# A change to a kernel

A Trainium2 kernel in raw Bass. Each change is traced through the code before it is run; then its result is given, and at the end why.

## The inputs

From the reference program:

~~~python
D_MODEL = 1024
BATCH = 1
SEQ = 128
DEPTH = 2
DEC_BATCH = 1
DEC_SEQ = 256
PAST_LEN = 128
GRID_W = 64
A_HEADS = 4
A_DH = 64
A_DV = 128
B_HEADS = 8
B_DH = 64
NA_ROWS = 8
NA_COLS = 16
C_HEADS = 4
C_DK = 64
C_DV = 128
RET_CHUNK = 128
N_BRANCH = 3
N_EXPERTS = 16
EXPERT_FF = 1024
EC_FACTOR = 2
ROPE_BASE = 10000.0
EPS = 1e-6
Q_BLOCK = 128
NEG_INF = -1e30
A_QK = A_HEADS * 2 * A_DH
A_V = A_HEADS * A_DV
B_W = B_HEADS * B_DH
C_QK = C_HEADS * C_DK
C_V = C_HEADS * C_DV
D_IN = 2 * A_QK + A_V + 3 * B_W + 2 * C_QK + 2 * C_V + N_BRANCH * D_MODEL
kernel_name = 'hybrid_diffusion_trunk_step'
~~~

The reference program's inputs, by name, type and shape:

~~~text
x_prompt: float32 [1, 128, 1024]
x_sample: float32 [1, 256, 1024]
cache_a_k: float32 [1, 2, 128, 4, 2, 64]
cache_a_v: float32 [1, 2, 128, 4, 128]
cache_b_k: float32 [1, 2, 128, 8, 64]
cache_b_v: float32 [1, 2, 128, 8, 64]
state_c_fwd: float32 [1, 2, 4, 64, 128]
state_c_bwd: float32 [1, 2, 4, 64, 128]
c: float32 [1, 1024]
c_ctx: float32 [1024]
w_mod: float32 [2, 1024, 6144]
b_mod: float32 [2, 6144]
norm_mix: float32 [2, 1024]
norm_ffn: float32 [2, 1024]
w_in: float32 [2, 1024, 7680]
diff_lambda: float32 [2, 4, 64]
diff_norm: float32 [2, 512]
na_rpb: float32 [2, 8, 15, 31]
ret_decay: float32 [2, 2, 4]
ret_norm: float32 [2, 512]
w_proj_a: float32 [2, 512, 1024]
w_proj_b: float32 [2, 512, 1024]
w_proj_c: float32 [2, 512, 1024]
w_out: float32 [2, 1024, 1024]
w_router: float32 [2, 1024, 16]
w_exp_gate: float32 [2, 16, 1024, 1024]
w_exp_up: float32 [2, 16, 1024, 1024]
w_exp_down: float32 [2, 16, 1024, 1024]
norm_final: float32 [1024]
~~~

## The kernel

This version passes the check below. Parts that the changes do not touch are left out, as marked.

~~~python
import math
from contextlib import ExitStack
import numpy as np
import concourse.bass as bass
from concourse import mybir
F32 = mybir.dt.float32
ALU = mybir.AluOpType
ACT = mybir.ActivationFunctionType
AX_X = mybir.AxisListType.X
P = 128
D = 1024
KD = D // P
NBLK = 3
T = NBLK * P
CTX = slice(0, P)
LAT = slice(P, T)
DEPTH = 2
GRID_W = 64
# ... lines 19 to 22 left out
NE = 16
CAP_CTX = 2 * P // NE
CAP_LAT = 2 * (T - P) // NE
HALF = P // 2
QUAD = 4
QUADS = NE // QUAD
SLOTS = 32
ROWS = CAP_LAT + CAP_CTX
# ... lines 31 to 33 left out
SLAB = 512
RING = 4
EXPERT_SLABS = 6
# ... lines 37 to 43 stand in the diff
CONST_AT = {}
_at = 0
for _name, _width in (("ident", P), ("ones", P), ("eps", 1), ("one", 1), ("slot", SLOTS), ("gather_experts", NE),
# ... lines 47 to 56 left out
TOKENS = T // 2
# ... lines 58 to 93 left out
    layer = np.zeros((DEPTH, 2), np.float32)
    for l in range(DEPTH):
        lam_init = 0.8 - 0.6 * math.exp(-0.3 * l)
        layer[l] = lam_init, 1.0 - lam_init
    return t, layer
def build(nc, x_in, cvec, cache_kT, cache_v, state_in_dram, w_mod, layer_vectors, layer_scalars,
# ... lines 100 to 104 left out
    with ctx:
# ... lines 106 to 223 left out
        hidT = square_mem[:, T:T + SLAB].rearrange("p (q h s) -> p q h s", q=4, h=2)
        last_hidT = act.rearrange("p (q h s) -> p q h s", q=4, h=2)
        out_lat = [kc_cols[:, half * SLAB:(half + 1) * SLAB] for half in range(2)]
        out_ctx = [flat(q_decay), flat(in_decay)]
# ... lines 228 to 233 left out
        LAT_ROWS, CTX_ROWS = slice(0, NE), slice(32, 32 + NE)
        psum = ctx.enter_context(nc.psum_tensor("psum", [P, 8, SLAB], F32))
        Z = [0, 1]
        S = [2, 3]
        TR = [4, 7]
# ... lines 239 to 245 stand in the diff
        def sem(name, per_layer=0):
            s = ctx.enter_context(nc.semaphore(name))
            counts.append((s, per_layer))
            return s
        counts = []
        def from_layer(layer):
            def at(s, n):
                return layer * [k for other, k in counts if other is s][0] + n
            return at
        slab_in = [sem(f"slab_in{i}") for i in range(RING)]
        slab_rest = [sem(f"slab_rest{i}") for i in range(RING)]
        spare_in = sem("spare_in", 64)
# ... lines 258 to 264 stand in the diff
        head_in = sem("head_in")
        const_in_sb = sem("const_in_sb")
# ... lines 267 to 371 left out
        pick_ready = sem("pick_ready", QUADS)
        pick_g_ready = sem("pick_g_ready", QUADS)
        xg_full = sem("xg_full", 4 * QUADS)
        xg_act = sem("xg_act", 2 * QUADS)
        xg_dve = sem("xg_dve", 2 * QUADS)
        ht_full = sem("ht_full", NE)
        ht_read = sem("ht_read", NE)
        pgT_full = sem("pgT_full", QUADS)
        pgT_read = sem("pgT_read", QUADS)
        gate_h = sem("gate_h", 2 * NE)
        up_h = sem("up_h", 2 * NE)
# ... lines 383 to 390 stand in the diff
        def chain(eng, s):
# ... lines 392 to 398 left out
        def transpose(out, in_):
            n = in_.shape[0]
            return M.matmul(out, in_, ident[0:n, 0:n], start=True, stop=True, is_transpose=True)
        UNITS = 12
        A_STEPS = UNITS + 2
        Z_FIRST = 11
        Z_GROUPS = ([(0, j, "T") for j in range(4)] + [(1, j, "T") for j in range(4)]
                    + [(2, j, "rows") for j in range(NBLK)]
                    + [(3, j, "T") for j in range(4)] + [(4, j, "T") for j in range(4)]
# ... lines 408 to 415 stand in the diff
        CHAIN = [[(0, 10), (1, 0), (1, 2)], [(1, 10), (1, 11)]]
        START_FILL = [[("mod", 0, 0), ("modT", 0, 0), ("mod", 0, 2), ("modT", 0, 2), ("mod", 0, 1), ("modT", 0, 1), ("mod", 0, 3), ("modT", 0, 3)],
                      [("mod", 1, 1), ("mod", 1, 3), ("modT", 1, 1), ("modT", 1, 3)]]
# ... lines 419 to 442 left out
        FILL = [x for l in range(DEPTH) for x in START_FILL[l] + [("z", l, g) for g in range(Z_FIRST)]
                + [y for step in A_FILL[l] + B_FILL[l] for y in step] + CHAIN_FILL[l]]
        def f_of(kind, l, i):
# ... lines 446 to 452 stand in the diff
            return (S if FILL[f] in START_FILL[0] + START_FILL[1] else Z)[f % 2]
# ... lines 454 to 460 left out
        def mod_rows(l, j):
            chain = CHAIN[0] + CHAIN[1]
            if (l, j) in chain:
                u = [m.index((l, j)) for m in CHAIN if (l, j) in m][0]
                return act if u == CHAIN_MODS - 1 else xgT[:, u * SLAB:(u + 1) * SLAB]
            if j in START_MODS[l]:
                u = START_MODS[l].index(j) % 2
                return probsT.rearrange("p a b t -> p (a b t)")[:, u * SLAB:(u + 1) * SLAB]
# ... lines 469 to 475 stand in the diff
                 for l in range(DEPTH)]
        def landed(l, n):
            before = sum(len([m for m in range(len(SLABS[k])) if m % RING == n % RING]) for k in range(l))
            return 16 * (before + n // RING + 1)
        def slab_source(l, n):
            kind, j = SLABS[l][n]
            w = [w_pa, w_pb, w_pc][j] if kind == "branch" else {"mod": w_mod, "w_in": w_in, "w_out": w_out}[kind]
            return w[l] if kind == "branch" else w[l, j]
        def slab_into(l, n):
            if SLABS[l][n][0] == "branch":
                return ring[:, n % RING].rearrange("p k n -> p (k n)").rearrange("p (k n) -> p k n", k=4)
# ... lines 487 to 493 stand in the diff
            return [dense_1, dense_2, wide_1, ring_slab(r[0]), dense_0, ring_slab(r[1]), ring_slab(r[2]), ring_slab(r[3]), wide_0]
        BUFFERS = [expert_buffers(l) for l in range(DEPTH)]
# ... lines 496 to 502 stand in the diff
                        + [hid] + [const[:, CONST_HEAD + n * SLAB:CONST_HEAD + (n + 1) * SLAB] for n in range(3)])
        def expert_landed(l, i):
# ... lines 505 to 517 stand in the diff
            if k in DVE_MODULATES:
                eng.wait_ge(h_dve, at(h_dve, DVE_MODULATES.index(k) + 1))
# ... lines 520 to 540 left out
        def wait_slab_free(eng, l, n):
            at = from_layer(l)
            kind, j = SLABS[l][n]
            if kind == "mod":
                eng.wait_ge(z_full, f_of("mod", l, j) + 1)
# ... lines 546 to 559 left out
        with nc.Block() as block:
            @block.sync
            def _(sp):
                def load_half(layer, n, part):
                    to, of = slab_into(layer, n), slab_source(layer, n)
                    half = to.shape[1] // 2
                    rows = slice(half * part, half * (part + 1))
                    sp.dma_start(to[:, rows], of[:, rows]).then_inc((slab_in, slab_rest)[part][n % RING], 16)
                def load_slab(layer, n):
                    load_half(layer, n, 0)
                    load_half(layer, n, 1)
# ... lines 571 to 581 left out
                for layer in range(DEPTH):
                    at = from_layer(layer)
                    def load_expert(i):
                        e, s = IN_PLACES[i]
                        w = (w_gate, w_up, w_down)[s // 2]
                        sp.dma_start(BUFFERS[layer][i % EXPERT_BUFFERS], w[layer, e, s % 2]).then_inc(expert_in[i % EXPERT_BUFFERS], 16)
                    def load_spare():
                        e, s = EXPERT_ORDER[SPARE]
                        cols = w_up[layer, e, s % 2].rearrange("p k n -> p (k n)")
# ... lines 591 to 594 left out
                        for to in (kc_cols, decay_cols, hid, const[:, CONST_HEAD:CONST_HEAD + 3 * SLAB]):
                            width = to.shape[1]
# ... lines 597 to 607 stand in the diff
                            sp.wait_ge(c_done, at(c_done, HEADS_C))
# ... lines 609 to 620 left out
                        else:
                            wait_slab_free(sp, layer, SLABS[layer].index(FREED_LAST[(3, 5, 6, 7).index(i)]))
                    after_first = len(FIRST_SLABS[layer])
                    early_at = SLABS[layer].index(("w_in", 13))
                    for n in range(after_first if layer == 0 else 0, len(SLABS[layer])):
                        if n == (after_first + 1 if layer == 0 else RING):
# ... lines 627 to 629 left out
                            else:
                                sp.wait_ge(chunk_ready, layer)
                                sp.wait_ge(sc_full, layer * KD * QUADS)
# ... lines 633 to 645 left out
                            wait_slab_free(sp, layer, n - RING)
# ... lines 647 to 653 stand in the diff
                    buffer_free(0)
# ... lines 655 to 662 left out
                    sp.dma_start(BUFFERS[layer][QUARTER][:, 3:4], quarter_w[:, 3:4]).then_inc(quarter_in, 16)
                    e, s = IN_PLACES[SPLIT]
                    w = (w_gate, w_up, w_down)[s // 2][layer, e, s % 2]
                    sp.dma_start(BUFFERS[layer][SPLIT][:, 0:2], w[:, 0:2]).then_inc(split_in, 16)
                    buffer_free(SPLIT)
# ... lines 668 to 674 stand in the diff
                        elif i < EXPERT_BUFFERS:
                            buffer_free(i)
# ... lines 677 to 683 stand in the diff
                for n in range(KD // 2):
# ... lines 685 to 690 left out
            def _(pool):
# ... lines 692 to 701 left out
                for layer in range(DEPTH):
# ... lines 703 to 710 left out
                    for b in bias:
                        rows = b.rearrange("p h (r c) -> p (h r) c", c=GRID_W)
                        G.tensor_tensor(rows, rows, c_("window").unsqueeze(1).to_broadcast([P, 32, GRID_W]), ALU.add).then_inc(bias_ready, 1)
                    count = 0
                    def combine(out, a, b, op, of=None):
                        nonlocal count
                        if of:
                            pool.wait_ge(combined, at(combined, of))
# ... lines 719 to 796 left out
                    for rows in out_ctx:
                        G.memset(rows, 0.0).then_inc(ctx_zero, 1)
                    add_squares(layer + 1, 0)
            @block.tensor
            def _(pe):
                def norm_part(bank, mixer, k, of_layer=None):
                    l = layer if of_layer is None else of_layer
                    added = ADDED[l, mixer]
                    pe.wait_ge(sq_ready, from_layer(l)(sq_ready, mixer * KD + k + 1))
                    M.matmul(psum[:, bank, 0:T], ones, squared[k % 4], start=k == added and k < KD - 1, stop=k == KD - 1).then_inc(sq_summed, 1)
# ... lines 807 to 819 left out
                for layer in range(DEPTH):
# ... lines 821 to 835 left out
                    def mod_slab(l, j, halves=(0, 1)):
# ... lines 837 to 845 left out
                        bank = bank_free(f)
# ... lines 847 to 853 left out
                    def mod_transposed(l, j):
                        f = f_of("modT", l, j)
                        same_bank = filler_bank(f) == filler_bank(f - 1)
                        pe.wait_ge(z_read, max(f_of("mod", l, j) + 1, f if same_bank else f - 1))
# ... lines 858 to 860 left out
                    def z_first_half(g):
                        n = SLABS[layer].index(("w_in", 0))
                        if g == 0:
                            first_half_here(n)
                        for k in range(KD // 2):
                            if g == 0:
                                chunk_ready_wait(pe, layer, k)
                            M.matmul(psum[:, filler_bank(f_of("z", layer, g)), 0:T], ring[:, n % RING, k, g * P:(g + 1) * P], hT[:, k, :],
                                     start=k == 0, stop=False)
                    def z_group(l, g):
# ... lines 871 to 875 left out
                        bank = bank_free(f)
                        cols = slice(j * P, (j + 1) * P)
# ... lines 878 to 888 left out
                    def a_norm(l, t):
                        f = f_of("norm", l, t)
                        pe.wait_ge(a_sq, at(a_sq, t + 1))
                        M.matmul(psum[:, bank_free(f), 0:T], ones, square[:, t % 2, :], start=True, stop=True).then_inc(z_full, 1)
                    def fill(step):
                        for kind, l, i in step:
                            {"mod": mod_slab, "modT": mod_transposed, "z": z_group, "norm": a_norm}[kind](l, i)
                    if layer == 0:
# ... lines 897 to 900 left out
                        fill(START_FILL[0][5:6])
                        z_first_half(1)
                        fill(START_FILL[0][6:7])
                        z_first_half(2)
                        fill(START_FILL[0][7:8])
# ... lines 906 to 915 stand in the diff
                    pe.wait_ge(rope_done, at(rope_done, 8))
                    pe.wait_ge(values_in, at(values_in, 16))
                    def scores(n):
# ... lines 919 to 925 left out
                        for i, part in halves:
                            cols, keys = (slice(0, P), CTX) if b == 0 else (slice(0, 2 * P), LAT)
# ... lines 928 to 1065 left out
                    def pair_product(kind, bank, side, weights, tokens):
                        cols = slice(side * TOKENS, (side + 1) * TOKENS)
                        chunks = tokens.shape[1]
# ... lines 1069 to 1136 left out
                    def out_product(kind, u, which):
# ... lines 1138 to 1143 left out
                        bank, side, w, tokens = {1: (a, 0, weights(0, 0), merged_quarter(0, 0)), 2: (b, 0, weights(1, 0), merged_quarter(0, 1)),
# ... lines 1145 to 1195 left out
                    def x_transposed(n):
                        b, half = divmod(n, 2)
# ... lines 1198 to 1232 left out
                    def gather(quad):
# ... lines 1234 to 1240 left out
                        for half in range(2):
                            chunks = range(4 * half, 4 * half + 4)
                            for k in chunks:
                                for b in (1, 2):
                                    last = M.matmul(psum[:, XG[half], (k % 4) * P:(k % 4 + 1) * P], x_rows[:, b, k * P:(k + 1) * P],
                                                    pick[:, b].rearrange("p e s -> p (e s)"), start=b == 1, stop=b == 2)
                            last.then_inc(xg_full, 1)
                            for k in chunks:
# ... lines 1249 to 1258 stand in the diff
                            else:
                                i = IN_PLACES.index((expert, s))
                                w = BUFFERS[layer][i % EXPERT_BUFFERS]
                                pe.wait_ge(expert_in[i % EXPERT_BUFFERS], expert_landed(layer, i))
                                if i == SPLIT:
                                    pe.wait_ge(split_in, at(split_in, 16))
                                if i == QUARTER:
                                    pe.wait_ge(quarter_in, at(quarter_in, 16))
                            if expert % QUAD == 0 and s < 2:
                                pe.wait_ge(xg_act, at(xg_act, 2 * (expert // QUAD) + s + 1))
                                pe.wait_ge(xg_dve, at(xg_dve, 2 * (expert // QUAD) + s + 1))
                            for kk in range(KD // 2):
                                k = (s % 2) * (KD // 2) + kk
                                for half in range(2):
                                    last = M.matmul(psum[HALF * half:HALF * (half + 1), bank, :], lhsT(k),
                                                    SPARE_BLOCKS[2 * kk + half] if spare else w[:, kk, half * SLAB:(half + 1) * SLAB], start=k == 0, stop=k == KD - 1)
                            last.then_inc(signal, 1)
# ... lines 1276 to 1280 left out
                    def gate_product(expert):
                        if expert >= 1:
                            pe.wait_ge(silu_ready, at(silu_ready, expert))
                        product(expert, 0, S[0], gate_h, gathered_chunk(expert))
                    def up_product(expert):
                        if expert >= 1:
                            pe.wait_ge(hid_ready, at(hid_ready, expert))
                        else:
                            pe.wait_ge(z_read, ALL_FILLERS[layer])
                        product(expert, 2, S[1], up_h, gathered_chunk(expert))
                    def hidden_transposed(expert):
                        pe.wait_ge(hid_ready, at(hid_ready, expert + 1))
                        if expert >= 1:
                            pe.wait_ge(ht_read, at(ht_read, expert))
                        for q in range(4):
                            last = transpose(psum[:, TR[0], q * P:(q + 1) * P], hid[:, q * P:(q + 1) * P])
                        last.then_inc(ht_full, 1)
                    def down_product(expert):
                        pe.wait_ge(ht_read, at(ht_read, expert + 1))
# ... lines 1300 to 1320 stand in the diff
                            pe.wait_ge(sc_read, at(sc_read, KD * quad))
# ... lines 1322 to 1338 stand in the diff
                            M.matmul(psum[:, SC[n % 4], CTX], out_ctx[n // 4][:, cols], pick_gT[:, CTX], start=True, stop=True)
                            M.matmul(psum[:, SC[n % 4], LAT], out_lat[n // 4][:, cols], pick_gT[:, LAT], start=True, stop=True).then_inc(sc_full, 1)
                    gather(0)
# ... lines 1342 to 1365 stand in the diff
                link = chain(sc, act_link)
                def copy_first(kind, u, layer):
                    at = from_layer(layer)
                    sc.wait_ge(pair_full[kind], at(pair_full[kind], 7 * u + 1))
                    if u >= 1:
# ... lines 1371 to 1380 stand in the diff
                            sc.wait_ge(w_read, at(w_read, k + 1))
                        elif layer:
                            sc.wait_ge(sc_read, at(sc_read, 0) - KD + k + 1)
                        if k >= 4:
                            sc.wait_ge(sq_added, added_by(layer, mixer) + max(2, k - 3))
                        elif first or layer:
                            sc.wait_ge(sq_summed, summed_by(layer, mixer))
                        A_.activation(squared[k % 4], xT[:, OUT_ORDER[k] if mixer else k, :], ACT.Square).then_inc(sq_ready, 1)
# ... lines 1389 to 1394 left out
                for layer in range(DEPTH):
# ... lines 1396 to 1409 left out
                    def read_mod(l, j):
# ... lines 1411 to 1416 left out
                        A_.activation(mod_rows(l, j), psum[:, filler_bank(f), :], ACT.Copy).then_inc(z_read, 1)
                    def read_modT(l, j):
                        f = f_of("modT", l, j)
                        sc.wait_ge(z_full, f + 1)
                        A_.activation(mod_parts(j).rearrange("p (c q g) -> p c q g", c=4, q=4),
                                      psum[:, filler_bank(f), :].rearrange("p (c q w) -> p c q w", c=4, q=4)[:, :, :, 0:2],
                                      ACT.Copy).then_inc(z_read, 1)
                    def read_z(l, g):
# ... lines 1425 to 1427 left out
                        if kind == "rows":
                            mixer = {2: 0, 5: 1, 7: 2}[slab]
                            A_.activation(v_rows[:, mixer, j, :], psum[:, filler_bank(f), :], ACT.Copy).then_inc(z_read, 1)
                        else:
                            chunk = {0: AQ, 1: AK, 3: BQ, 4: BK, 6: CQ, 8: CG}[slab] + j
                            s = SCALE if chunk in (CK, CK + 1) else 1.0
                            A_.activation(zT[:, chunk, :], psum[:, filler_bank(f), 0:T], ACT.Copy, scale=s).then_inc(z_read, 1)
# ... lines 1435 to 1515 left out
                    def read_o(n):
                        mixer, u = divmod(n, UNITS)
                        if u % NBLK == NBLK - 1:
                            c = u // NBLK
                            sc.wait_ge(o_full, at(o_full, n + 1))
                            A_.activation(zT[:, (AQ, BQ)[mixer] + c, :], psum[:, O[c % 2], 0:T], ACT.Copy).then_inc(o_read, 1)
# ... lines 1522 to 1551 left out
                    A_.activation(ctx_state.rearrange("p d c e -> p (d c e)"), psum[:, TR[0], :], ACT.Copy).then_inc(st_ev, 1)
# ... lines 1553 to 1555 left out
                    def inverse_norm(h):
# ... lines 1557 to 1560 left out
                        A_.activation(c_rs[:, h % 2, :], psum[:, TR[1], 0:T], ACT.Ln, scale=1.0 / P, bias=c_("eps")).then_inc(crs, 1)
# ... lines 1562 to 1565 left out
                    def head_read(h):
# ... lines 1567 to 1572 left out
                        A_.activation(c_raw[:, h % 2, :], psum[:, O[h % 2], 0:T], ACT.Copy).then_inc(co_read, 1)
# ... lines 1574 to 1601 left out
                    A_.activation(rs_columns, psum[:, TR[0], 0:6], ACT.Copy).then_inc(rs_col_read, 1)
# ... lines 1603 to 1623 left out
                    def silu(expert):
                        sc.wait_ge(gate_h, at(gate_h, 2 * expert + 2))
                        if expert >= 1:
                            sc.wait_ge(hid_ready, at(hid_ready, expert))
                        A_.activation(act, psum[:, S[0], :], ACT.Silu).then_inc(silu_ready, 1)
# ... lines 1629 to 1663 stand in the diff
                link(A_.activation(rs[:], psum[:, TR[0], 0:T], ACT.Ln, scale=1.0 / D, bias=c_("eps")))
                A_.activation(rs[:], rs[:], ACT.Exp, scale=-0.5).then_inc(rs_ready, 1)
            @block.vector
            def _(dve):
                then = chain(dve, dve_link)
                def finish_mods(l, first, last):
                    dve.wait_ge(vec_in, 16)
                    dve.wait_ge(z_read, f_of("modT", l, last) + 1)
                    cols = slice(4 * first, 4 * (last + 1))
                    n = 4 * (last + 1 - first)
                    of = mod_columns[:, 32 * first:32 * (last + 1)].rearrange("p (c q g) -> p c g q", q=4, g=2)
# ... lines 1675 to 1677 left out
                def finish_first(l, part):
                    finish_mods(l, part, part)
                    finish_mods(l, 2 + part, 2 + part)
                    finish_scale(l, scale_mix_all, slice(8 + 4 * part, 12 + 4 * part), slice(48 + 4 * part, 52 + 4 * part),
                                 slice(4 * part, 4 * part + 4)).then_inc(mod1_ready, 1)
# ... lines 1683 to 1688 left out
                for layer in range(DEPTH):
# ... lines 1690 to 1809 left out
                    for kind, (b, d) in enumerate(((0, 0), (0, 1), (1, 0), (2, 1))):
                        rows = psum[:, S[b // 2], (b % 2) * 2 * P:(b % 2 + 1) * 2 * P].rearrange("p (h e) -> p h e", h=4)
# ... lines 1812 to 1934 left out
                    V.tensor_tensor(tmp[:, 1, LAT], psum[:, TR[1], LAT], rs[:, LAT], ALU.mult).then_inc(lgT_read, 1)
# ... lines 1936 to 1948 left out
                    for r in range(CAP_LAT // 8):
                        rows = slice(0, CTX_ROWS.stop) if r < CAP_CTX // 8 else LAT_ROWS
                        then(V.max(best[rows], left[rows, 0:2 * P]))
                        then(V.match_replace(left[rows, 0:2 * P], best[rows], left[rows, 0:2 * P], -1.0))
                    rows = slice(0, CTX_ROWS.stop)
                    then(V.tensor_scalar(chosen[rows, 0:2 * P], left[rows, 0:2 * P], 0.0, None, ALU.is_lt))
                    then(V.tensor_tensor_scan(place[rows, 0:2 * P], chosen[rows, 0:2 * P], chosen[rows, 0:2 * P], 0.0, ALU.add, ALU.max))
                    V.tensor_tensor(place[rows, 0:2 * P], place[rows, 0:2 * P], chosen[rows, 0:2 * P], ALU.mult).then_inc(slots_ready, 1)
                    dve.wait_ge(slots_tr, at(slots_tr, 1))
                    V.tensor_copy(slot_of[:, 0], psum[:, TR[1], 0:NE]).then_inc(slots_ev, 1)
                    V.tensor_copy(slot_of[:, 1:NBLK], psum[:, TR[0], NE:NBLK * NE].rearrange("p (b e) -> p b e", b=NBLK - 1)).then_inc(slots_ev, 1)
# ... lines 1960 to 1980 left out
                    def gated(expert):
                        dve.wait_ge(silu_ready, at(silu_ready, expert + 1))
                        dve.wait_ge(up_h, at(up_h, 2 * expert + 2))
# ... lines 1984 to 1991 stand in the diff
                                                              in1=xT[:, n, cols], op0=ALU.mult, op1=ALU.add)
                            last.then_inc(sc_read, 1)
# ... lines 1994 to 2000 stand in the diff
                        if e == 1:
# ... lines 2002 to 2005 left out
                        if nth == 1:
                            dve.wait_ge(pgT_full, at(pgT_full, quad + 1))
# ... lines 2008 to 2018 stand in the diff
                            dve.wait_ge(ctx_zero, at(ctx_zero, 2))
# ... lines 2020 to 2033 stand in the diff
                dve.wait_ge(rs_ready, 2 * DEPTH + 1)
# ... lines 2035 to 2044 left out
def kernel(**inputs):
# ... lines 2046 to 2069 left out
    def slabs(w, n):
        d, rows, cols = w.shape
        return w.reshape(d, rows // P, P, n, cols // n).transpose(0, 3, 2, 1, 4)
    def expert_slabs(w):
# ... lines 2074 to 2081 stand in the diff
        return columns.reshape(DEPTH, 2, P, KD, SLAB)
    feeds = [
        ("x", x.reshape(T, KD, P).transpose(2, 1, 0)),
# ... lines 2085 to 2121 left out
~~~

## The check

Each version is built for the chip and then run in the instruction-level simulator with its race detector on. The run must end, and the outputs must be finite and agree with the reference within bounds. A version can fail by a data race, a semaphore race, a deadlock, NaN or inf, wrong values, a read of memory that it has not written, or a refusal by the build. The simulator fills memory that was never written with NaN and refuses most reads of bytes that still belong to an earlier tile. The race detector takes semaphore waits and drains, with what follows from them, as order. Queue order serves between TensorE's matmuls and transposes, except in the row-tile case below; on another engine it does not order a compute instruction's write after an earlier compute instruction's read, whatever the distance. It also counts as data races, when nothing orders them, two engines on one PSUM bank and 32-partition quadrant, reads included; two matmuls from different row tiles of one tiling mode into one bank and quadrant; and two Pool instructions in which different Q7 cores both read or both write the same 16 partitions, the cores being counted from each operand's start partition. A wait on an engine's compute instruction covers its earlier compute instructions. Most reads of SBUF or PSUM bytes last written under another tensor's name are refused, padding included.

## Change 1, to the kernel above

~~~diff
--- before.py
+++ after.py
@@ -37,7 +37,7 @@
 EXPERT_BUFFERS = 9
 CHAIN_MODS = 3
 ADDED = {(0, 0): 4, (0, 1): 7, (1, 0): 4, (1, 1): 7, (2, 0): 4}
-BEGUN = (4, 2)
+BEGUN = (4, 4)
 GAIN_BY_ACT = (6, 7)
 DVE_MODULATES = (3, 6, 7)
 DENSE = 3 * KD * SLAB + 1552
@@ -239,7 +239,8 @@
         O = [5, 6]
         X_BANKS = S + Z + O
         XG = [Z[0], Z[1], O[0], O[1]]
-        LAST_BANKS = [S[1], TR[0]]
+        def last_psum(expert, part):
+            return psum[:, {NE - 2: (TR[1], S[0]), NE - 1: (S[1], TR[0])}[expert][part], 0:SLAB // 2]
         SC = [Z[0], Z[1], O[0], O[1]]
         def pair_banks(kind, u):
             return S + Z if (kind, u) == ("gate", PAIRS + 1) else {"gate": S + O, "branch": TR + Z}[kind]
@@ -258,7 +259,8 @@
         split_in = sem("split_in", 16)
         quarter_in = sem("quarter_in", 16)
         expert_in = [sem(f"expert_in{i}") for i in range(EXPERT_BUFFERS)]
-        last_rest = [sem(f"last_rest{i}", 16) for i in range(2)]
+        last_rest = [sem(f"last_rest{i}", 16) for i in range(4)]
+        last_end = sem("last_end", 16)
         chain_in = [sem(f"chain_in{i}") for i in range(CHAIN_MODS)]
         rows_in = sem("rows_in")
         x_loaded = sem("x_loaded")
@@ -383,8 +385,8 @@
         silu_ready = sem("silu_ready", NE)
         hid_ready = sem("hid_ready", NE)
         down_full = sem("down_full", 2 * NE)
-        down_act = sem("down_act", NE + 1)
-        down_dve = sem("down_dve", NE + 1)
+        down_act = sem("down_act", NE + 2)
+        down_dve = sem("down_dve", NE + 2)
         sc_full = sem("sc_full", KD * QUADS)
         sc_read = sem("sc_read", KD * QUADS)
         V, A_, G, M = nc.vector, nc.scalar, nc.gpsimd, nc.tensor
@@ -408,8 +410,10 @@
                     + [(5, j, "rows") for j in range(NBLK)]
                     + [(6, j, "T") for j in range(4)] + [(7, j, "rows") for j in range(NBLK)]
                     + [(8, j, "T") for j in range(4)])
+        LAST_PARTS = [(NE - 2, 0), (NE - 1, 0), (NE - 2, 1), (NE - 1, 1)]
         EXPERT_ORDER = ([(0, s) for s in range(4)]
-                        + [x for e in range(NE) for x in [(e + 1, s) for s in range(4) if e + 1 < NE] + [(e, 4), (e, 5)]])
+                        + [x for e in range(NE - 2) for x in [(e + 1, s) for s in range(4)] + [(e, 4), (e, 5)]]
+                        + [(NE - 1, s) for s in range(4)] + [(e, 4 + part) for e, part in LAST_PARTS])
         assert len(EXPERT_ORDER) == NE * EXPERT_SLABS
         START_MODS = [[0, 2, 1, 3], [1, 3]]
         DENSE_MODS = [[4, 5, 6, 7, 8, 9, 11], [4, 5, 6, 7, 8, 9]]
@@ -446,7 +450,7 @@
             return FILL.index((kind, l, i))
         DENSE_FILLERS = [f_of("mod", l, 10) for l in range(DEPTH)]
         def filler_bank(f):
-            if FILL[f] in (("z", 0, 2), ("z", 0, 3)):
+            if FILL[f] in [("z", l, g) for l in range(DEPTH) for g in (2, 3)]:
                 return O[FILL[f][2] - 2]
             if FILL[f] in CHAIN_FILL[0][EARLY_CHAIN[0]:]:
                 return S[1]
@@ -469,7 +473,7 @@
             return (square, tmp)[DENSE_MODS[l].index(j) % 2].rearrange("p u t -> p (u t)")[:, 0:SLAB]
         def mod_parts(j):
             return mod_columns[:, 32 * j:32 * j + 32]
-        FIRST_SLABS = [[("mod", 0), ("mod", 2), ("mod", 1), ("w_in", 0), ("mod", 3)], [("mod", 1), ("mod", 3), ("w_in", 0)]]
+        FIRST_SLABS = [[("mod", 0), ("mod", 2), ("mod", 1), ("w_in", 0), ("mod", 3)], [("mod", 1), ("w_in", 0), ("mod", 3)]]
         SLABS = [FIRST_SLABS[l] + [("w_in", j) for j in range(1, 6)] + [("mod", j) for j in DENSE_MODS[l][0:MODS_IN_A]]
                  + [("w_in", 6), ("w_in", 7), ("mod", DENSE_MODS[l][3]), ("mod", DENSE_MODS[l][4]), ("w_in", 8)] + [("mod", j) for j in DENSE_MODS[l][5:]]
                  + [x for b in range(3) for x in (("w_in", 9 + 2 * b), ("branch", b), ("w_in", 10 + 2 * b))] + [("w_out", 0), ("w_out", 1)]
@@ -487,7 +491,7 @@
             return ring[:, n % RING]
         def ring_of(l, slab):
             return SLABS[l].index(slab) % RING
-        FREED_LAST = [("w_in", 14), ("branch", 2), ("w_out", 0), ("w_out", 1)]
+        FREED_LAST = [("branch", 2), ("w_in", 14), ("w_out", 0), ("w_out", 1)]
         def expert_buffers(l):
             r = [ring_of(l, x) for x in FREED_LAST]
             assert sorted(r) == list(range(RING))
@@ -496,7 +500,7 @@
         def ring_position(l, r):
             return (3, 5, 6, 7)[[ring_of(l, x) for x in FREED_LAST].index(r)]
         SPLIT, QUARTER = 7, 8
-        CHAIN_AT = [3, 4, 5, 6, 7, 8]
+        CHAIN_AT = [5, 4, 3]
         IN_PLACES = [x for i, x in enumerate(EXPERT_ORDER) if i != SPARE]
         OF_BUFFER = [len([i for i in range(len(IN_PLACES)) if i % EXPERT_BUFFERS == b]) for b in range(EXPERT_BUFFERS)]
         SPARE_BLOCKS = ([kc_cols[:, n * SLAB:(n + 1) * SLAB] for n in range(2)] + [decay_cols[:, n * SLAB:(n + 1) * SLAB] for n in range(2)]
@@ -505,13 +509,15 @@
             return 16 * (l * OF_BUFFER[i % EXPERT_BUFFERS] + i // EXPERT_BUFFERS + 1)
         def last_in_buffer(b):
             return max(i for i in range(len(IN_PLACES)) if i % EXPERT_BUFFERS == b)
-        LAST_DOWN = ((NE - 1, 4), (NE - 1, 5))
-        assert EXPERT_ORDER[-2:] == list(LAST_DOWN)
+        FIRST_LAST = len(IN_PLACES) - len(LAST_PARTS)
+        assert IN_PLACES[FIRST_LAST:] == [(e, 4 + part) for e, part in LAST_PARTS]
         def whole_slab(x):
             return x.rearrange("p k n -> p (k n)").rearrange("p (k n) -> p k n", k=KD)
         def expert_used(l, i):
             e, s = IN_PLACES[i]
             signal = (gate_h, up_h, down_full)[s // 2]
+            if i >= FIRST_LAST:
+                return signal, from_layer(l)(signal, 2 * (NE - 2) + i - FIRST_LAST + 1)
             return signal, from_layer(l)(signal, 2 * e + s % 2 + 1)
         def chunk_ready_wait(eng, l, k):
             at = from_layer(l)
@@ -597,11 +603,14 @@
                             sp.dma_start(to, cols[:, at_block:at_block + width]).then_inc(spare_in, 16)
                             at_block += width
                     def load_last(i):
-                        part = i - (len(IN_PLACES) - 2)
-                        for half in range(2):
-                            rows = slice(half * KD // 2, (half + 1) * KD // 2)
-                            signal = (expert_in[i % EXPERT_BUFFERS], last_rest[part])[half]
-                            sp.dma_start(whole_slab(BUFFERS[layer][i % EXPERT_BUFFERS])[:, rows], whole_slab(w_down[layer, NE - 1, part])[:, rows]).then_inc(signal, 16)
+                        e, part = LAST_PARTS[i - FIRST_LAST]
+                        to, of = whole_slab(BUFFERS[layer][i % EXPERT_BUFFERS]), whole_slab(w_down[layer, e, part])
+                        sp.dma_start(to[:, 0:4], of[:, 0:4]).then_inc(expert_in[i % EXPERT_BUFFERS], 16)
+                        if i + 1 < len(IN_PLACES):
+                            sp.dma_start(to[:, 4:KD], of[:, 4:KD]).then_inc(last_rest[i - FIRST_LAST], 16)
+                        else:
+                            sp.dma_start(to[:, 4:6], of[:, 4:6]).then_inc(last_rest[i - FIRST_LAST], 16)
+                            sp.dma_start(to[:, 6:KD], of[:, 6:KD]).then_inc(last_end, 16)
                     EARLY = 3
                     def buffer_free(i):
                         if i < EARLY:
@@ -647,7 +656,12 @@
                         else:
                             signal, count = expert_used(layer - 1, last_in_buffer(ring_position(layer - 1, n % RING)))
                             sp.wait_ge(signal, count)
-                        load_slab(layer, n)
+                        if layer and SLABS[layer][n] == ("w_in", 0):
+                            load_half(layer, n, 0)
+                        else:
+                            load_slab(layer, n)
+                        if layer and n + 1 == after_first:
+                            load_half(layer, SLABS[layer].index(("w_in", 0)), 1)
                     for c, (l, j) in enumerate(CHAIN[layer]):
                         buffer_free(CHAIN_AT[c])
                         sp.dma_start(whole_slab(BUFFERS[layer][CHAIN_AT[c]]), w_mod[l, j]).then_inc(chain_in[c], 16)
@@ -668,7 +682,7 @@
                     sp.dma_start(BUFFERS[layer][SPLIT][:, 2:4], w[:, 2:4]).then_inc(expert_in[SPLIT], 16)
                     buffer_free(QUARTER)
                     sp.dma_start(BUFFERS[layer][QUARTER][:, 0:3], quarter_w[:, 0:3]).then_inc(expert_in[QUARTER], 16)
-                    for i in [3, 4, 5] + list(range(EXPERT_BUFFERS, len(IN_PLACES))):
+                    for i in CHAIN_AT + list(range(EXPERT_BUFFERS, len(IN_PLACES))):
                         if i in CHAIN_AT[0:len(CHAIN[layer])]:
                             l, j = CHAIN[layer][CHAIN_AT.index(i)]
                             sp.wait_ge(z_full, f_of("mod", l, j) + 1)
@@ -677,7 +691,7 @@
                         else:
                             signal, count = expert_used(layer, i - EXPERT_BUFFERS)
                             sp.wait_ge(signal, count)
-                        if i >= len(IN_PLACES) - 2:
+                        if i >= FIRST_LAST:
                             load_last(i)
                         else:
                             load_expert(i)
@@ -906,10 +920,12 @@
                         z_first_half(3)
                     else:
                         norm_sum(TR[0], 0)
-                        fill(START_FILL[layer][0:2])
+                        fill(START_FILL[layer][0:1])
                         z_first_half(0)
-                        fill(START_FILL[layer][2:4])
                         z_first_half(1)
+                        fill(START_FILL[layer][1:4])
+                        z_first_half(2)
+                        z_first_half(3)
                     for g in range(Z_FIRST):
                         z_group(layer, g)
                     pe.wait_ge(keys_in, at(keys_in, 16))
@@ -1249,10 +1265,8 @@
                                 last = M.matmul(psum[:, XG[2 + half], (k % 4) * HALF:(k % 4 + 1) * HALF], x_rows[:, 0, k * P:(k + 1) * P],
                                                 pick[:, 0, :, 0:CAP_CTX], start=True, stop=True)
                             last.then_inc(xg_full, 1)
-                    def product(expert, s0, bank, signal, lhsT, between=None):
+                    def product(expert, s0, bank, signal, lhsT):
                         for s in (s0, s0 + 1):
-                            if between and s > s0:
-                                between()
                             spare = EXPERT_ORDER[SPARE] == (expert, s)
                             if spare:
                                 pe.wait_ge(spare_in, at(spare_in, 64))
@@ -1300,21 +1314,22 @@
                         if expert >= 1:
                             pe.wait_ge(down_act, at(down_act, expert))
                             pe.wait_ge(down_dve, at(down_dve, expert))
-                        product(expert, 4, TR[1], down_full, lambda k: hidT[:, k % 4, k // 4, :],
-                                (lambda: hidden_transposed(NE - 1)) if expert == NE - 2 else None)
-                    def last_down_product():
-                        pe.wait_ge(ht_read, at(ht_read, NE))
-                        for part in range(2):
-                            i = IN_PLACES.index(LAST_DOWN[part])
-                            w = whole_slab(BUFFERS[layer][i % EXPERT_BUFFERS])
-                            pe.wait_ge(expert_in[i % EXPERT_BUFFERS], expert_landed(layer, i))
-                            for k in range(KD):
-                                if k == KD // 2:
-                                    pe.wait_ge(last_rest[part], at(last_rest[part], 16))
-                                for side in range(2):
-                                    last = M.matmul(psum[HALF * side:HALF * (side + 1), LAST_BANKS[part], 0:SLAB // 2], last_hidT[:, k % 4, k // 4, :],
-                                                    w[:, k, side * SLAB // 2:(side + 1) * SLAB // 2], start=k == 0, stop=k == KD - 1)
-                            last.then_inc(down_full, 1)
+                        product(expert, 4, TR[1], down_full, lambda k: hidT[:, k % 4, k // 4, :])
+                    def last_down_part(n):
+                        expert, part = LAST_PARTS[n]
+                        i = FIRST_LAST + n
+                        w = whole_slab(BUFFERS[layer][i % EXPERT_BUFFERS])
+                        rows = hidT if expert == NE - 2 else last_hidT
+                        pe.wait_ge(expert_in[i % EXPERT_BUFFERS], expert_landed(layer, i))
+                        for k in range(KD):
+                            if k == KD // 2:
+                                pe.wait_ge(last_rest[n], at(last_rest[n], 16))
+                            if k == 6 and n + 1 == len(LAST_PARTS):
+                                pe.wait_ge(last_end, at(last_end, 16))
+                            for side in range(2):
+                                last = M.matmul(last_psum(expert, part)[HALF * side:HALF * (side + 1)], rows[:, k % 4, k // 4, :],
+                                                w[:, k, side * SLAB // 2:(side + 1) * SLAB // 2], start=k == 0, stop=k == KD - 1)
+                        last.then_inc(down_full, 1)
                     def picks_transposed(quad):
                         pe.wait_ge(pick_g_ready, at(pick_g_ready, quad + 1))
                         if quad >= 1:
@@ -1322,17 +1337,17 @@
                         for b in range(NBLK):
                             last = transpose(psum[:, SC[3], b * P:(b + 1) * P], pick_g[:, b].rearrange("p e s -> p (e s)"))
                         last.then_inc(pgT_full, 1)
-                    def scatter(quad):
+                    def scatter(quad, chunks=range(KD)):
                         pe.wait_ge(down_act, at(down_act, QUAD * (quad + 1)))
                         pe.wait_ge(down_dve, at(down_dve, QUAD * (quad + 1)))
                         pe.wait_ge(pgT_read, at(pgT_read, quad + 1))
                         if quad + 1 < QUADS:
                             pe.wait_ge(xg_act, at(xg_act, 2 * (quad + 2)))
                             pe.wait_ge(xg_dve, at(xg_dve, 2 * (quad + 2)))
-                        for n in range(KD):
+                        for n in chunks:
                             if quad == QUADS - 1 and n == 4:
-                                pe.wait_ge(down_act, at(down_act, NE + 1))
-                                pe.wait_ge(down_dve, at(down_dve, NE + 1))
+                                pe.wait_ge(down_act, at(down_act, NE + 2))
+                                pe.wait_ge(down_dve, at(down_dve, NE + 2))
                             if n >= 4:
                                 pe.wait_ge(sc_read, at(sc_read, KD * quad + n - 3))
                             cols = slice((n % 4) * P, (n % 4 + 1) * P)
@@ -1342,24 +1357,29 @@
                     fill(CHAIN_FILL[layer][EARLY_CHAIN[layer] + 1:])
                     gate_product(0)
                     up_product(0)
-                    for e in range(NE):
+                    for e in range(NE - 1):
                         quad, nth = divmod(e, QUAD)
-                        if e + 1 < NE:
-                            gate_product(e + 1)
-                        if e + 1 < NE:
-                            hidden_transposed(e)
+                        gate_product(e + 1)
+                        hidden_transposed(e)
                         if nth == 0 and quad:
                             scatter(quad - 1)
                         if nth == 1:
                             picks_transposed(quad)
-                        if e + 1 < NE:
-                            up_product(e + 1)
+                        up_product(e + 1)
                         if nth == 2 and quad + 1 < QUADS:
                             gather(quad + 1)
-                        if e + 1 < NE:
+                        if e + 2 < NE:
                             down_product(e)
-                    last_down_product()
-                    scatter(QUADS - 1)
+                    hidden_transposed(NE - 1)
+                    pe.wait_ge(down_act, at(down_act, NE - 2))
+                    pe.wait_ge(down_dve, at(down_dve, NE - 2))
+                    last_down_part(0)
+                    pe.wait_ge(ht_read, at(ht_read, NE))
+                    last_down_part(1)
+                    last_down_part(2)
+                    scatter(QUADS - 1, range(4))
+                    last_down_part(3)
+                    scatter(QUADS - 1, range(4, KD))
                 norm_sum(TR[0], 0, DEPTH)
             @block.scalar
             def _(sc):
@@ -1371,10 +1391,10 @@
                         sc.wait_ge(pair_summed[kind], at(pair_summed[kind], 4 * u - 3))
                     to = pair_first[kind] if u < PAIRS else out_first[kind]
                     A_.activation(to, psum[:, pair_banks(kind, u)[0], 0:TOKENS], ACT.Copy).then_inc(pair_copied[kind], 1)
-                def squares(layer, mixer):
+                def squares(layer, mixer, chunks=range(KD)):
                     at = from_layer(layer)
                     first = mixer * KD
-                    for k in range(KD):
+                    for k in chunks:
                         if mixer and k == 5:
                             copy_first("gate", PAIRS + 1, layer)
                         if mixer:
@@ -1629,35 +1649,34 @@
                     read_gathered(0)
                     read(CHAIN_FILL[layer][EARLY_CHAIN[layer] + 1:])
                     silu(0)
-                    for e in range(NE):
+                    for e in range(NE - 1):
                         quad, nth = divmod(e, QUAD)
-                        if e + 1 < NE:
-                            silu(e + 1)
+                        silu(e + 1)
                         if e + 2 == NE:
                             sc.wait_ge(silu_ready, at(silu_ready, NE))
                             A_.preload_act_table_set("natural_log_exp_and_others")
-                        if e + 1 < NE:
-                            sc.wait_ge(ht_full, at(ht_full, e + 1))
-                            A_.activation(hidT.rearrange("p q h s -> p (q h s)"), psum[:, TR[0], :], ACT.Copy).then_inc(ht_read, 1)
-                        if e + 2 == NE:
-                            sc.wait_ge(ht_full, at(ht_full, NE))
-                            A_.activation(act, psum[:, TR[0], :], ACT.Copy).then_inc(ht_read, 1)
+                        sc.wait_ge(ht_full, at(ht_full, e + 1))
+                        A_.activation(hidT.rearrange("p q h s -> p (q h s)"), psum[:, TR[0], :], ACT.Copy).then_inc(ht_read, 1)
                         if nth == 2 and quad + 1 < QUADS:
                             read_gathered(quad + 1)
-                        if e + 1 == NE:
+                        if e + 2 == NE:
                             break
                         sc.wait_ge(down_full, at(down_full, 2 * e + 2))
                         for half in range(2):
                             last = A_.activation(out_lat[half][SLOTS * nth:SLOTS * (nth + 1)], psum[HALF * half:HALF * half + CAP_LAT, TR[1], :], ACT.Copy)
                         last.then_inc(down_act, 1)
-                    for part in range(2):
-                        sc.wait_ge(down_full, at(down_full, 2 * NE - 1 + part))
+                    sc.wait_ge(ht_full, at(ht_full, NE))
+                    A_.activation(act, psum[:, TR[0], :], ACT.Copy).then_inc(ht_read, 1)
+                    for n, (e, part) in enumerate(LAST_PARTS):
+                        if n + 1 == len(LAST_PARTS):
+                            squares(layer + 1, 0, range(3))
+                        sc.wait_ge(down_full, at(down_full, 2 * (NE - 2) + n + 1))
                         for side in range(2):
                             cols = slice(side * SLAB // 2, (side + 1) * SLAB // 2)
-                            last = A_.activation(out_lat[part][SLOTS * (QUAD - 1):SLOTS * QUAD, cols],
-                                                 psum[HALF * side:HALF * side + CAP_LAT, LAST_BANKS[part], 0:SLAB // 2], ACT.Copy)
+                            last = A_.activation(out_lat[part][SLOTS * (e % QUAD):SLOTS * (e % QUAD + 1), cols],
+                                                 last_psum(e, part)[HALF * side:HALF * side + CAP_LAT], ACT.Copy)
                         last.then_inc(down_act, 1)
-                    squares(layer + 1, 0)
+                    squares(layer + 1, 0, range(3, KD))
                 for k in GAIN_BY_ACT:
                     A_.activation(hT[:, k, :], xT[:, k, :], ACT.Copy, scale=final_gain[:, k:k + 1]).then_inc(y_act, 1)
                 sc.wait_ge(sq_summed, summed_by(DEPTH, 1))
@@ -1984,8 +2003,8 @@
                         if expert >= 1:
                             dve.wait_ge(ht_full, at(ht_full, expert))
                         V.tensor_tensor(hid, act, psum[:, S[1], :], ALU.mult).then_inc(hid_ready, 1)
-                    def residual(quad):
-                        for n in range(KD):
+                    def residual(quad, chunks=range(KD)):
+                        for n in chunks:
                             dve.wait_ge(sc_full, at(sc_full, KD * quad + n + 1))
                             for g, cols in enumerate((CTX, LAT)):
                                 last = V.scalar_tensor_tensor(out=xT[:, n, cols], in0=psum[:, SC[n % 4], cols], scalar=modT[:, 40 + n, g:g + 1],
@@ -1994,7 +2013,7 @@
                     choose(0)
                     read_gathered(0)
                     gated(0)
-                    for e in range(NE):
+                    for e in range(NE - 1):
                         quad, nth = divmod(e, QUAD)
                         if nth == 0 and quad:
                             residual(quad - 1)
@@ -2008,11 +2027,10 @@
                             V.tensor_copy(pick_gT, psum[:, SC[3], 0:T]).then_inc(pgT_read, 1)
                             if quad + 1 < QUADS:
                                 choose(quad + 1)
-                        if e + 1 < NE:
-                            gated(e + 1)
+                        gated(e + 1)
                         if nth == 2 and quad + 1 < QUADS:
                             read_gathered(quad + 1)
-                        if e + 1 == NE:
+                        if e + 2 == NE:
                             break
                         dve.wait_ge(down_full, at(down_full, 2 * e + 2))
                         if e == 0:
@@ -2020,14 +2038,16 @@
                         for half in range(2):
                             last = V.tensor_copy(out_ctx[half][SLOTS * nth:SLOTS * nth + CAP_CTX], psum[HALF * half + CAP_LAT:HALF * half + ROWS, TR[1], :])
                         last.then_inc(down_dve, 1)
-                    for part in range(2):
-                        dve.wait_ge(down_full, at(down_full, 2 * NE - 1 + part))
+                    for n, (e, part) in enumerate(LAST_PARTS):
+                        if n + 1 == len(LAST_PARTS):
+                            residual(QUADS - 1, range(4))
+                        dve.wait_ge(down_full, at(down_full, 2 * (NE - 2) + n + 1))
                         for side in range(2):
                             cols = slice(side * SLAB // 2, (side + 1) * SLAB // 2)
-                            last = V.tensor_copy(out_ctx[part][SLOTS * (QUAD - 1):SLOTS * (QUAD - 1) + CAP_CTX, cols],
-                                                 psum[HALF * side + CAP_LAT:HALF * side + ROWS, LAST_BANKS[part], 0:SLAB // 2])
+                            last = V.tensor_copy(out_ctx[part][SLOTS * (e % QUAD):SLOTS * (e % QUAD) + CAP_CTX, cols],
+                                                 last_psum(e, part)[HALF * side + CAP_LAT:HALF * side + ROWS])
                         last.then_inc(down_dve, 1)
-                    residual(QUADS - 1)
+                    residual(QUADS - 1, range(4, KD))
                 dve.wait_ge(sc_read, DEPTH * KD * QUADS)
                 for k in range(KD - len(GAIN_BY_ACT)):
                     V.tensor_scalar(hT[:, k, :], xT[:, k, :], final_gain[:, k:k + 1], None, ALU.mult).then_inc(y_dve, 1)
@@ -2074,8 +2094,9 @@
         return w.reshape(DEPTH, NE, 2, KD // 2, P, D).transpose(0, 1, 2, 4, 3, 5)
     def down_slabs(w):
         rows = _np.array(expert_slabs(w))
-        columns = w[:, NE - 1].reshape(DEPTH, KD, P, 2, SLAB).transpose(0, 3, 2, 1, 4)
-        rows[:, NE - 1] = columns.reshape(DEPTH, 2, P, KD // 2, D)
+        for e in (NE - 2, NE - 1):
+            columns = w[:, e].reshape(DEPTH, KD, P, 2, SLAB).transpose(0, 3, 2, 1, 4)
+            rows[:, e] = columns.reshape(DEPTH, 2, P, KD // 2, D)
         return rows
     def out_slabs(w):
         columns = w.reshape(DEPTH, KD, P, 2, 2, SLAB // 2).transpose(0, 3, 2, 4, 1, 5)
~~~

### Trace

1. Hunks in order.
   - `BEGUN` is now (4, 4).
   - `LAST_BANKS` becomes `last_psum`: expert 14 on banks 7 and 2, expert 15 on banks 3 and 4.
   - `last_rest` grows to four, `last_end` is new, and `down_act`/`down_dve` count NE+2.
   - `LAST_PARTS` reorders the last four slabs.
   - `filler_bank` puts layer 1's z groups 2 and 3 on O.
   - `FIRST_SLABS[1]` and `FREED_LAST` are permuted, and `CHAIN_AT` becomes [5, 4, 3].
   - `FIRST_LAST`, `expert_used`, `load_last` and the split load of ("w_in", 0) follow.
   - PE gets a new layer-1 start, `last_down_part` and a split `scatter`.
   - ACT splits `squares`, DVE splits `residual`, and the host relays expert 14's down weights.

2. Order and indices. `EXPERT_ORDER` holds 4 + 14*6 + 4 + 4 = 96, so its assert holds. `SPARE` removes one w_up slab, so `IN_PLACES` has 95 entries and `FIRST_LAST` is 91. Slabs 91 to 94 go to buffers 1, 2, 3 and 4. Loads 91 and 94 wait for uses of 82 and 85. With the spare early in the order, these are (14,1) and (13,4), both used before any last part. No cycle arises there.

3. Counts. `down_full` gets 2 per expert for 0..13 = 28, then four parts give 32 = 2*NE. `expert_used` gives 2*14 + i - 91 + 1, so slab 93 yields 31; consumers wait 29, 30, 31, 32. `down_act` gets 14 + 4 = 18 = NE + 2, as does `down_dve`. `ht_read` gets 15 + 1 = 16. All agree with the per-layer figures.

4. DMA signals. Parts 0..2 send k 0..3 to `expert_in` and k 4..7 to `last_rest[n]`. Part 3 sends k 4, 5 to `last_rest[3]` and k 6, 7 to `last_end`. PE waits at k == 4 and, for the last part, at k == 6. Each wait asks the full 16, which the Trainium skill's DMA page requires before data counts as landed. Each signal has one load per layer except `expert_in`, whose next load follows a use.

5. Are the four banks free? Bank 7 was read for expert 13; `pe.wait_ge(down_act, at(down_act, NE - 2))` and its DVE twin cover both readers. Bank 3 held up 15, read by `gated(15)`; `hidden_transposed(15)` waits `hid_ready` 16. Bank 2 held gate 15, read by `silu(15)`; `gated(15)` waits `silu_ready` 16 before raising `hid_ready` 16. Bank 4 held the transpose; `pe.wait_ge(ht_read, at(ht_read, NE))` precedes parts 1 to 3. All four are ordered.

6. The removed `down_product(14)` carried `ht_read` 15. `hidden_transposed(15)` waits `ht_read` 15 itself, so part 0 sees the new `hidT`. `hidT` is rewritten only after ACT's wait for `down_full` 28, so down 13 has finished. `act` is overwritten after `ht_full` 16, hence after DVE read it for `hid`. These hold.

7. Do ACT and DVE collide on a part's bank? ACT reads partitions 0..31 and 64..95; DVE reads 32..47 and 96..111. The quadrants differ, which the Trainium skill's PSUM page says may be accessed together. Outputs start at rows 64 and 96. The two PE halves write partitions 0 and 64, so each `start` clears other quadrants.

8. Tail loop. PE issues parts 0, 1, 2, scatter 0..3, part 3, scatter 4..7. The first scatter waits `down_act` 16, met after parts (14,0) and (15,0). These fill columns 0..511, which are `out_lat[0]` and `out_ctx[0]`, the only ones chunks 0..3 use. DVE copies three parts, then `residual(..., range(4))` waits `sc_full`. ACT copies three, then squares 0..2 wait `sc_read` for chunks 0..2. Neither awaits part 3, so no cycle. Scatter 4 waits 18, and `sc_read` frees each SC bank before reuse.

9. Do early squares overwrite something part 3 still reads? The definition of `squared` is left out. If it lies in `square_mem`, `hidT`'s last reader is part 2, and ACT has waited `down_full` 31 before squaring. Part 3 reads `act` and buffer 4. Nothing printed puts `squared` in either, so no fault is shown.

10. Removed iteration e = 15. Its nth is 3: no residual, transpose, choose or gather. The printed loops cover nth 1 of the last quad at e = 13. Dropping e = 15 loses only the silu and hidden work that was already guarded out.

11. `CHAIN_AT` = [5, 4, 3] with swapped `FREED_LAST`. Chain mod 0 still takes the ring place of ("w_in", 14), mod 1 `dense_0`, mod 2 the place of ("branch", 2). The physical placement of these mods is as before. In layer 1 CHAIN has two, so 5 and 4 wait for mods and 3 goes through `buffer_free(3)`. PE consumes these buffers after the chain fills, so 5, 4, 3 is only a load order.

12. Layer 1 slabs. n = 0, 1, 2 are mod 1, w_in 0, mod 3 in ring places 0, 1, 2. At n = 1 only part 0 of w_in 0 is loaded; at n = 2, `n + 1 == after_first`, so part 1 follows mod 3. Both halves post once, to `slab_in[1]` and `slab_rest[1]`. Place waits for layer 0's experts come from the new `expert_used`.

13. Layer 1 z halves write banks without `bank_free`. Groups 0, 1 use Z and 2, 3 use O: banks 0, 1, 5, 6, last used by scatter 4..7. `norm_sum` waits for squares, which wait `sc_read` to chunk 7, so DVE's reads are over. Later fillers 4 and 5 return to Z through `bank_free`, whose body is left out but serves layer 0's same placement. O is next used by attention after `rope_done` 8, which needs groups 2 and 3 read as AQ chunks.

14. Can `z_first_half(0)` before mod 3 deadlock? It needs `hT` chunks 0..3, modulated by mods 0 and 2, which CHAIN[0] made in layer 0. The old order already ran it before modT 1 and modT 3. If ACT reads mod 3 before producing those chunks, PE would stall on itself; that ACT order is left out. Layer 0 runs halves 0 and 1 before its mod 3 (fill entry 6), so the scheme works there. The point stays open for layer 1, without evidence of a cycle.

15. Banks 2, 3 for layer 1's mods and bank 4 for `norm_sum` follow PE's waits for `down_act` and `down_dve` 18. The host reshape for experts 14 and 15 gives [DEPTH, 2, P, 4, 1024], matching `whole_slab`.

16. Weighing: no printed line yields a fault. The riskiest new access is part 2 on bank 2, closed by `hid_ready` 16; the residual doubt is a stall at layer 1's start through unseen ACT order, then the place of `squared`. A pass is the likelier forecast.

Verdict before the run: it passes the check (chance of passing: 66 in 100).

### Result

The version passed the check. It also gave the right result on a Trainium2 chip.

## Why change 1 passed

A near version failed with a data race:

~~~text
PsumBankConflict: PSUM bank conflict (core 0): PE WRITE(psum) and the earlier Activation READ(psum) both use PSUM bank 7, partitions 0-31, and nothing orders them: the earlier instruction is Activation instruction #369 and engine PE is only synchronized with Activation instructions through #368.
Prior Instruction I-8027 : ACT Activation wait:S[down_full]>=29 out=[dt.float32@kcT_set+65536:[[1024, 32], [1, 256]]] in=[dt.float32@psum_set+3584:[[4096, 32], [1, 256]], 0, 1, 0] func=ActivationFunctionType.Copy 
[cut]
~~~

From that version to this one:

~~~diff
--- before.py
+++ after.py
@@ -241,5 +241,5 @@
         XG = [Z[0], Z[1], O[0], O[1]]
         def last_psum(expert, part):
-            return psum[:, TR[1], part * SLAB // 2:(part + 1) * SLAB // 2] if expert == NE - 2 else psum[:, (S[1], TR[0])[part], 0:SLAB // 2]
+            return psum[:, {NE - 2: (TR[1], S[0]), NE - 1: (S[1], TR[0])}[expert][part], 0:SLAB // 2]
         SC = [Z[0], Z[1], O[0], O[1]]
         def pair_banks(kind, u):
~~~

Expert 14 has two parts in flight at the tail: PE runs part (14, 0), then (15, 0), then (14, 1), while ACT copies the first out of bank 7. Between those matmuls PE waits only for `ht_read` 16 and for weights; its next wait on `down_act` is in `scatter`, after (14, 1). The return line of `last_psum` therefore carries the case: `{NE - 2: (TR[1], S[0]), NE - 1: (S[1], TR[0])}` gives banks 7, 2, 3 and 4, so no part writes a bank another part's reader holds. Bank 2's earlier reader, `silu(15)`, is behind `hid_ready` 16.

The near version put both parts of expert 14 in `TR[1]`, at columns 0 to 255 and 256 to 511. Its message names an ACT read waiting for `down_full` 29, at element 3584 = 7 * 512, written out at 65536 = 64 * 1024: part (14, 0), side 0. The PE write is unnamed, likely side 0 of (14, 1). PE is ordered through #368, likely the `act` copy that raises `ht_read` 16, one short of #369.

The rule is the check's and the Trainium skill's PSUM page's: bank and 32-partition quadrant decide, and disjoint columns do not help. The page has such a pair collide in hardware; the near version on a chip is not run.

The trace in hindsight. The forecast was right. Step 5 decided it: with the four banks listed in step 1 it shows each one's earlier readers finished. Step 16 picks the right access, part 2 on bank 2, but `hid_ready` 16 only clears gate 15. That (14, 1) must avoid bank 7, where ACT may still read (14, 0), is never said; step 7 asks only about ACT against DVE. Steps 2 (`SPARE`), 9 (`squared`), 13 (`bank_free`, `norm_sum`) and 14 (ACT's order; layer 0's half 0) rest on left-out lines. The result settles the doubts of steps 9 and 14: no stall and no overwrite appeared.

To carry over. When a change lets TensorE start a second product before another engine's copy of the first is waited for, check that the two outputs lie in different PSUM banks or quadrants; separate columns of one bank are not enough.
